# Transformer block: three-branch sparse attention, gated convolution, and gated feed-forward layer

A Trainium2 kernel in Tile, and a series of changes to it. Each change is traced through the code, then its result is given.

The kernel splits fp32 operands into high and low float32r parts and forms each dense product from three matmuls in PSUM. Attention runs as 32 generator units: a unit scores, exponentiates and scales `P` up to `yield "scored"`, and its transposes and value products follow as `pend` while the next unit is scored. Between these steps `fill` draws dense projections from the list `work`, and the convolution taps after the first run on the vector engine. Tiles share slots by tag, with `bufs` slots for each, and semaphores generated from the tracked reads and writes order the engines. From unit 31 on the merged result goes through `w_out`, the feed-forward layer and the final normalisation.

## The inputs

The reference program's inputs, by name, type and shape:

~~~text
x: float32 [1, 512, 1024]
positions: int32 [1, 512]
norm_mix_g: float32 [1024]
w_in: float32 [1024, 6704]
cmp_k_pos: float32 [32, 64]
cmp_k_w1: float32 [2048, 256]
cmp_k_w2: float32 [256, 64]
cmp_v_pos: float32 [32, 64]
cmp_v_w1: float32 [2048, 256]
cmp_v_w2: float32 [256, 64]
conv_w: float32 [31, 1, 1024]
conv_b: float32 [1024]
conv_norm_g: float32 [1024]
conv_norm_b: float32 [1024]
w_conv_out: float32 [1024, 1024]
b_conv_out: float32 [1024]
w_out: float32 [1024, 1024]
norm_ffn_g: float32 [1024]
w_ffn_gate: float32 [1024, 2816]
w_ffn_up: float32 [1024, 2816]
w_ffn_down: float32 [2816, 1024]
norm_final_g: float32 [1024]
~~~

## The kernel

This version passes the check below. Parts that the changes do not touch are left out, as marked.

~~~python
import math
from contextlib import ExitStack
import concourse.bass as bass
import concourse.tile as tile
from concourse import mybir
from concourse._compat import with_exitstack
from concourse.masks import make_identity
F32 = mybir.dt.float32
F32R = mybir.dt.float32r
BF = mybir.dt.bfloat16
I32 = mybir.dt.int32
AF = mybir.ActivationFunctionType
OP = mybir.AluOpType
AX = mybir.AxisListType
PSUM = bass.MemoryType.PSUM
D = 1024
S = 512
KT = D // 128
NT = S // 128
DFF = 2816
FT = DFF // 128
TAPS = 31
NCMP = 32
THETA = 500000.0
EPS = 1e-6
NEG = -1e30
TWO_PI = 2.0 * math.pi
C_Q, C_KC, C_VC, C_KS, C_VS, C_KW, C_VW = 0, 1024, 1280, 1536, 1792, 2048, 2304
C_GN, C_UA, C_UB, C_GA, C_GC = 2560, 2608, 3632, 4656, 5680
# ... lines 30 to 38 left out
):
# ... lines 40 to 42 left out
    cp = ctx.enter_context(tc.tile_pool(name="const", bufs=1))
    wp = ctx.enter_context(tc.tile_pool(name="weights", bufs=6))
    rp = ctx.enter_context(tc.tile_pool(name="res", bufs=2, side="right"))
    apstack = ExitStack()
    ap = apstack.enter_context(tc.tile_pool(name="acts", bufs=16, side="right"))
    psum_a = ExitStack()
    ps = psum_a.enter_context(tc.tile_pool(name="ps", bufs=1, space=PSUM))
    bstack = ExitStack()
    bp = bstack.enter_context(tc.tile_pool(name="mid", bufs=8))
    kp = bstack.enter_context(tc.tile_pool(name="keys", bufs=4))
    astack = ExitStack()
    pa = astack.enter_context(tc.tile_pool(name="att", bufs=1))
    def acts(name, dt=F32):
        return ap.tile([128, S], dt, name=name, tag="A")
    def mid(name, tag="Z"):
        return bp.tile([128, 544 if tag == "Z" else S], F32, name=name, tag=tag)
    phase = {"early": True, "n": 0, "lo_dve": False, "fine": False}
    def dense(name):
        tag = "dense"
        if phase["early"] and phase["lo_dve"]:
            phase["n"] += 1
            tag = ("sc", "dense")[phase["n"] % 2]
        return ps.tile([128, 512], F32, name=name, tag=tag, bufs=2 if tag == "dense" else 3)
    def scp(name):
        return ps.tile([128, 512], F32, name=name, tag="sc", bufs=3)
    def trp(name):
        return ps.tile([128, 512], F32, name=name, tag="tr", bufs=2)
    idn = cp.tile([128, 128], F32, name="idn")
    make_identity(nc, idn)
    idb = cp.tile([128, 128], BF, name="idb")
    nc.vector.tensor_copy(idb, idn)
    ones = cp.tile([128, 128], F32, name="ones")
    nc.vector.memset(ones, 1.0 / D)
    half = cp.tile([128, 4], F32, name="half")
    nc.vector.memset(half, -0.5)
    epsc = cp.tile([128, 1], F32, name="epsc")
    nc.vector.memset(epsc, EPS)
    def rstd_of(ss, n):
        r = cp.tile([128, n], F32, name="rstd", tag="rstd", bufs=4)
        nc.vector.tensor_scalar(r, ss, 1.0 / D, EPS, op0=OP.mult, op1=OP.add)
        nc.gpsimd.tensor_tensor(r, r, half[:, :n], op=OP.pow)
        return r
    warm = cp.tile([128, 1], F32, name="warm")
    nc.scalar.activation(warm, epsc, AF.Square)
    hs = [pa.tile([128, 1056], F32, name=f"x{t}", tag="S4", bufs=4) for t in range(NT)]
    def load_x(t):
        nc.sync.dma_start(hs[t][:, :D], x2[t * 128:(t + 1) * 128, :])
    WG = 2
    def wload_raw(src, k0, nk, c0, ncol):
        pieces = []
        for a in range(0, nk, WG):
            n = min(WG, nk - a)
            raw = wp.tile([128, WG, 256], F32, name="wr", tag="wr", bufs=6)
            r0 = (k0 + a) * 128
            nc.sync.dma_start(raw[:, :n, :ncol],
                              src[r0:r0 + n * 128, c0:c0 + ncol].rearrange("(k p) n -> p k n", p=128))
            pieces.append((raw, n))
        return pieces
    def wload(src, k0, nk, c0, ncol, pieces=None, on_dve=None, tile=None):
        on_dve = phase["lo_dve"] if on_dve is None else on_dve
        eng = nc.vector if on_dve else nc.gpsimd
        tile = tile or (lambda name: wp.tile([128, WG, 256], F32R, name=name, tag=name))
        res = []
        for raw, n in pieces or wload_raw(src, k0, nk, c0, ncol):
            hi, lo = tile("wh"), tile("wl")
            st = n if phase["early"] else min(n, 2)
            for a in range(0, n, st):
                sl = slice(a, min(a + st, n))
                nc.scalar.copy(hi[:, sl, :ncol], raw[:, sl, :ncol])
                eng.tensor_sub(lo[:, sl, :ncol], raw[:, sl, :ncol], hi[:, sl, :ncol].bitcast(F32))
            res += [(hi[:, j, :], lo[:, j, :]) for j in range(n)]
        return res
    def wload_wide(src, k, c0, ncol=512):
        wide = [wp.tile([128, WG, 256], dt, name=n, tag=n, bufs=6 if n == "wr" else None)
                .rearrange("p a b -> p (a b)") for n, dt in (("wr", F32), ("wh", F32R), ("wl", F32R))]
        raw, hi, lo = (w[:, :ncol] for w in wide)
        nc.sync.dma_start(raw, src[k * 128:(k + 1) * 128, c0:c0 + ncol])
        nc.scalar.copy(hi, raw)
        (nc.vector if phase["lo_dve"] else nc.gpsimd).tensor_sub(lo, raw, hi.bitcast(F32))
        return hi, lo
    load_x(0)
    load_x(1)
# ... lines 125 to 127 left out
    vst = pa.tile([48, 128], F32, name="vst", tag="pt", bufs=5)
    vecs = [norm_mix_g, conv_b, conv_norm_g, conv_norm_b, b_conv_out, norm_ffn_g]
    for i, v in enumerate(vecs):
        nc.scalar.dma_start(vst[8 * i:8 * i + 8, :], v.rearrange("(a p) -> a p", p=128))
    pv0 = trp("tvec")
    nc.tensor.transpose(pv0[:, :48], vst, idn[:48, :48])
    vec = cp.tile([128, 6, 8], F32, name="vec")
# ... lines 135 to 139 left out
    def norm_x(ts):
        rs = []
        for t in ts:
            ss = cp.tile([128, 1], F32, name="ss", tag="ss", bufs=4)
            sq = pa.tile([128, D], BF, name="xsq", tag="pt", bufs=5)
            nc.scalar.activation(sq, hs[t][:, :D], AF.Square, accum_out=ss)
            rs.append(rstd_of(ss, 1))
        for j in range(2):
            for t, r in zip(ts, rs):
                h = hs[t][:, 512 * j:512 * j + 512]
                last = nc.vector.tensor_scalar(h, h, r, None, op0=OP.mult)
        return last.ins
    for th in range(2):
        if th == 0:
            scaled = norm_x((0, 1))
        else:
            with tc.issue_after(evac.ins):
                norm_x((2, 3))
        hsl = slice(256 * th, 256 * th + 256)
        for k in range(KT):
            p = trp("hT")
            for j in range(2):
                nc.tensor.transpose(p[:, j * 128:(j + 1) * 128], hs[2 * th + j][:, k * 128:(k + 1) * 128], idn)
            ev = nc.scalar.activation(hT_hi[k][:, hsl], p[:, :256], AF.Copy, scale=g_mix[:, k:k + 1])
            if k == 1:
                evac = ev
            nc.vector.scalar_tensor_tensor(hT_lo[k][:, hsl], p[:, :256], g_mix[:, k:k + 1],
                                           hT_hi[k][:, hsl].bitcast(F32), op0=OP.mult, op1=OP.subtract)
            if th == 0 and k in (1, 4):
                with tc.issue_after(scaled):
                    ws0.append(wload(None, 0, 4, 0, 256, pieces=raw0[len(ws0)], on_dve=True))
    pst = cp.tile([4, 128], I32, name="pst")
    nc.sync.dma_start(pst, positions.rearrange("b (a p) -> (b a) p", p=128))
    cst = pa.tile([124, 2, 128], F32, name="cst", tag="pt", bufs=5)
    nc.sync.dma_start(
        cst, conv_w.rearrange("j o (a p) -> (j o a) p", p=128).rearrange("(u r) p -> r u p", r=124))
    def mm3(o, lh, ll, rh, rl, first, last):
        nc.tensor.matmul(o, lh, rh, start=first, stop=False, skip_group_check=True)
        nc.tensor.matmul(o, lh, rl, start=False, stop=False, skip_group_check=True)
        nc.tensor.matmul(o, ll, rh, start=False, stop=last, skip_group_check=True)
    def chan_g(src, c0, act_hi, act_lo, evac, ncol=256, halves=((0, S),), ws=None):
        nm_ = (ncol + 127) // 128
        given, ws = ws, ws or []
        def part(p, m, kh, kk, n0=0, n1=S):
            wh, wl = ws[kh][kk]
            w = min(128, ncol - 128 * m)
            sl = slice(128 * m, 128 * m + w)
            k = 4 * kh + kk
            mm3(p[:w, n0:n1], wh[:, sl], wl[:, sl], act_hi[k][:, n0:n1], act_lo[k][:, n0:n1],
                k == 0, k == KT - 1)
        fine = phase["fine"]
        if fine:
            ws.append(wload(src, 0, 4, c0, ncol))
            yield 0
        p = [dense("pch") for _ in range(nm_)]
        for n0, n1 in halves:
            for kh in range(2):
                if not fine and not given and n0 == 0:
                    ws.append(wload(src, 4 * kh, 4, c0, ncol))
                for m in range(nm_):
                    if fine and m == 0 and kh == 0:
                        ws.append(wload(src, 4, 4, c0, ncol))
                    for kk in range(4):
                        part(p[m], m, kh, kk, n0, n1)
                        if fine and kk < 3:
                            yield 640
                    if kh and n1 == S:
                        evac(m, p[m])
                    if fine:
                        yield 640
                if not fine:
                    yield 0
# ... lines 212 to 214 left out
        def part(p, u, kh, j, kk):
            wh, wl = ws[kh][kk]
            t = tts[2 * u + j]
            sl = slice(128 * t, 128 * t + 128)
            k = 4 * kh + kk
            mm3(p[:, 256 * j:256 * j + 256], act_hi[k][:, sl], act_lo[k][:, sl], wh, wl,
                k == 0 and j == 0, k == KT - 1)
# ... lines 222 to 243 left out
    def chan(*a, **k):
        for _ in chan_g(*a, **k):
            pass
    def tok(*a, **k):
        for _ in tok_g(*a, **k):
            pass
# ... lines 250 to 252 left out
    cw = cp.tile([128, TAPS, 8], F32, name="cw")
    nc.vector.tensor_scalar(cw.rearrange("p a b -> p (a b)"), pc0[:, :248], 0.5, None, op0=OP.mult)
    psf = cp.tile([4, 128], F32, name="psf")
# ... lines 256 to 258 left out
    post = cp.tile([128, NT], F32, name="post")
    nc.vector.tensor_copy(post, pp0[:, :4])
    inv = cp.tile([128, 8], F32, name="inv")
    for i in range(8):
        nc.vector.memset(inv[:, i:i + 1], float(THETA ** (-(2.0 * i) / 16.0)))
    ang = cp.tile([128, NT, 8], F32, name="ang")
    nc.vector.tensor_tensor(ang, post[:, :, None].to_broadcast([128, NT, 8]),
                            inv[:, None, :].to_broadcast([128, NT, 8]), op=OP.mult)
    MAGIC = 12582912.0
    kq = cp.tile([128, NT, 8], F32, name="kq")
# ... lines 269 to 281 left out
    mdiag = cp.tile([128, 288], BF, name="mdiag")
# ... lines 283 to 288 left out
    for i in range(NT):
        m = mdiag[:, 128:160] if i == 0 else cp.tile([128, NCMP], BF, name=f"mcmp{i}")
# ... lines 291 to 295 left out
    valid = cp.tile([128, 1], F32, name="valid")
# ... lines 297 to 301 left out
    def ub_g(c, **kw):
        def ev(m, p):
            z = zs[2 * c + m]
            nc.vector.memset(z[:, 0:TAPS - 1], 0.0)
            z_done[0] = nc.scalar.activation(z[:, TAPS - 1:TAPS - 1 + S], p, AF.Tanh, scale=0.5).ins
        return chan_g(w_in, C_UB + 256 * c, hT_hi, hT_lo, ev, **kw)
    def ua_g(c):
        def ev(m, p):
            z = zs[2 * c + m][:, TAPS - 1:TAPS - 1 + S]
            nc.vector.scalar_tensor_tensor(z, z, 1.0, p, op0=OP.add, op1=OP.mult)
        return chan_g(w_in, C_UA + 256 * c, hT_hi, hT_lo, ev)
    def run_all(*gens):
        gens = list(gens)
        while gens:
            for g_ in list(gens):
                if next(g_, gens) is gens:
                    gens.remove(g_)
    run_all(ub_g(0, halves=((0, 256), (256, S)), ws=ws0))
    sn = cp.tile([128, NT, 8], F32, name="sn")
    cs = cp.tile([128, NT, 8], F32, name="cs")
# ... lines 322 to 326 left out
    cos2 = cp.tile([128, NT, 2, 8], F32, name="cos2")
    nc.vector.tensor_copy(cos2, cs[:, :, None, :].to_broadcast([128, NT, 2, 8]))
    nsn = cp.tile([128, NT, 8], F32, name="nsn")
# ... lines 330 to 335 left out
    gate = cp.tile([128, NT, 48], F32, name="gate")
    def rope_rows(p, u, nh, dst):
        c2, ns, sp = rope
        pv = p.rearrange("p j (h d) -> p j h d", d=64)
        tb = lambda a, n: a[:, u:u + 2, None, :].to_broadcast([128, 2, nh, n])
        A = pa.tile([128, 2, nh, 16], F32, name="ropeA", tag="ropeA", bufs=1)
        B = pa.tile([128, 2, nh, 16], F32, name="ropeB", tag="ropeB", bufs=1)
        nc.vector.tensor_tensor(A, pv[:, :, :, 0:16], tb(c2, 16), op=OP.mult)
        nc.vector.tensor_tensor(B[:, :, :, 0:8], pv[:, :, :, 8:16], tb(ns, 8), op=OP.mult)
        nc.vector.tensor_tensor(B[:, :, :, 8:16], pv[:, :, :, 0:8], tb(sp, 8), op=OP.mult)
        dst(A, B)
    ktile = [kp.tile([128, 1056], F32R, name=f"kst{g}", tag="K") for g in range(4)]
    def key_blk(j, b):
        o = 544 + 128 * j if b else 128 * (3 - j)
        return slice(o, o + 128)
    def roped_tokens(c0, evT):
        tiles = []
        def ev(u, p):
            kd = pa.tile([128, 2, 4, 64], F32, name="kd", tag="pt", bufs=5)
            nc.scalar.copy(kd[:, :, :, 16:64], p.rearrange("p j (h d) -> p j h d", d=64)[:, :, :, 16:64])
            def dst(A, B):
                nc.vector.tensor_add(kd[:, :, :, 0:16], A, B)
            rope_rows(p, u, 4, dst)
            tiles.append(kd)
# ... lines 360 to 366 left out
    def cmp_raw(c0, roped):
        raw = [pa.tile([128, S], F32, name="kcraw", tag="q", bufs=8) for _ in range(2)]
        def evT(gp, q):
            for gg in range(2):
                v = q[64 * gg:64 * gg + 64, :].rearrange("p (u a) -> p a u", a=2)
                for a in range(2):
                    nc.scalar.copy(raw[gp][64 * a:64 * a + 64, 256 * gg:256 * gg + 256], v[:, a, :])
# ... lines 374 to 377 left out
        def ev(u, p):
            kd = pa.tile([128, 2, 4, 64], F32, name="kd", tag="pt", bufs=5)
            nc.scalar.copy(kd.rearrange("p j h d -> p j (h d)"), p)
            tiles.append(kd)
# ... lines 382 to 389 left out
    def cmp_prep(raw, pos, w2):
        pstg = pa.tile([16, 128], F32, name="pstg", tag="pstg", bufs=1)
# ... lines 392 to 394 left out
        pt = pa.tile([128, 16], F32, name="cpos", tag="cpos", bufs=1)
        nc.vector.tensor_copy(pt, pp[:, :16])
        w2t = pa.tile([128, 2, 64], F32, name="w2t", tag="w2t", bufs=1)
        nc.scalar.dma_start(w2t, w2.rearrange("(k p) n -> p k n", p=128))
        parts = []
        for ab in range(2):
            tmp = rp.tile([128, 1024], F32, name="kctmp", tag="qd")
            hi = pa.tile([128, 1056], F32R, name="kchi", tag="S4", bufs=4)
            lo = pa.tile([128, 1056], F32R, name="kclo", tag="S4", bufs=4)
# ... lines 404 to 414 left out
    def cmp_mlp(prep, w1, res):
        parts, w2t = prep
        hp = ps.tile([128, 512], F32, name="phid", tag="pv", bufs=1)
# ... lines 418 to 427 left out
        hid = pa.tile([128, 256], F32, name="hid", tag="pt", bufs=5)
        nc.scalar.activation(hid, hp[:, :256], AF.Silu)
        res.extend((hid, w2t))
    def hid_T(hid):
        tp = trp("thid")
        for kk in range(2):
            nc.tensor.transpose(tp[:, 128 * kk:128 * kk + 128], hid[:, 128 * kk:128 * kk + 128], idn)
        return tp
    def fin_k(hid, w2t):
        tp = hid_T(hid)
        hT = pa.tile([128, 2, 128], F32, name="hTk", tag="pt", bufs=5)
        nc.vector.tensor_copy(hT.rearrange("p a b -> p (a b)"), tp[:, :256])
        o = trp("pkc")
        for kk in range(2):
            nc.tensor.matmul(o[:64, :128], w2t[:, kk, :], hT[:, kk, :], start=(kk == 0), stop=(kk == 1))
        for g in range(4):
            sl = slice(32 * g, 32 * g + 32)
            nc.scalar.copy(ktile[g][0:64, 512:544], o[:64, sl])
            nc.vector.tensor_sub(ktile[g][64:128, 512:544], o[:64, sl], ktile[g][0:64, 512:544].bitcast(F32))
    vcmp = pa.tile([128, 4, 128], F32R, name="vcmp")
    nc.gpsimd.memset(vcmp.bitcast(F32), 0.0)
    def fin_v(hid, w2t):
        tp = hid_T(hid)
        hT = pa.tile([128, 2, 4, 2, 32], F32, name="hTv", tag="pt", bufs=5)
        tv = tp[:, :256].rearrange("p (k g n) -> p k g n", k=2, g=4)
        for kk in range(2):
            nc.vector.tensor_copy(hT[:, kk], tv[:, kk, :, None, :].to_broadcast([128, 4, 2, 32]))
        o = trp("pvc")
        for g in range(4):
            for kk in range(2):
                nc.tensor.matmul(o[:64, 64 * g:64 * g + 64], hT[:, kk, g].rearrange("p a n -> p (a n)"),
                                 w2t[:, kk, :], start=(kk == 0), stop=(kk == 1))
        ov = o[:64, :256].rearrange("p (g d) -> p g d", d=64)
        nc.scalar.copy(vcmp[0:64, :, 0:64], ov)
        nc.vector.tensor_sub(vcmp[0:64, :, 64:128], ov, vcmp[0:64, :, 0:64].bitcast(F32))
    def keys(c0, b):
        def evT(gp, q):
            for gg in range(2):
                r = slice(64 * gg, 64 * gg + 64)
                r2 = slice(64 - 64 * gg, 128 - 64 * gg)
                K = ktile[2 * gp + gg]
# ... lines 469 to 478 left out
    def values(c0, b):
        vt = pa.tile([128, NT, 4, 2, 64], F32R, name=f"v{b}")
        def ev(u, p):
            for j in range(p.shape[1]):
                pj = p[:, j, :].rearrange("p (g d) -> p g d", d=64)
                nc.scalar.copy(vt[:, u + j, :, 0, :], pj)
                nc.vector.tensor_sub(vt[:, u + j, :, 1, :], pj, vt[:, u + j, :, 0, :].bitcast(F32))
        vals.append(vt)
        if not b:
            return tok_g(w_in, c0, hT_hi, hT_lo, ev)
        return values_gates(ev)
    def values_gates(ev):
        n = 304
        p = [dense("pvg"), dense("pvg"), ps.tile([128, 512], F32, name="pvg", tag="pv", bufs=1), trp("pvg")]
        ws = []
        def part(t, k):
            sl = slice(128 * t, 128 * t + 128)
            mm3(p[t][:, :n], hT_hi[k][:, sl], hT_lo[k][:, sl], *ws[k], k == 0, k == KT - 1)
        for k in range(4):
            ws.append(wload_wide(w_in, k, C_VW, n))
            for t in range(NT):
                part(t, k)
        yield
        for k in range(4, KT):
            ws.append(wload_wide(w_in, k, C_VW, n))
        for t in range(NT):
            for k in range(4, KT):
                part(t, k)
            ev(t, p[t][:, None, 0:256])
            nc.scalar.activation(gate[:, t, :], p[t][:, 256:n], AF.Tanh, scale=0.5)
        nc.vector.tensor_scalar(gate, gate, 0.5, 0.5, op0=OP.mult, op1=OP.add)
        nc.vector.tensor_scalar(gate[:, 0, 0:16], gate[:, 0, 0:16], valid, None, op0=OP.mult)
        yield
    def query_dense(g, qd):
        def ev(u, p):
            d = rp.tile([128, 2, 4, 2, 64], F32, name="qd", tag="qd")
            pv = p.rearrange("p j (h d) -> p j h d", d=64)
            for j in range(2):
                nc.scalar.activation(d[:, j, :, :, 0:64],
                                     pv[:, j, :, None, 0:64].to_broadcast([128, 4, 2, 64]), AF.Copy,
                                     scale=0.125)
            def dst(A, B, eng=nc.vector):
                for j in range(2):
                    eng.tensor_tensor(d[:, j, :, :, 0:16], A[:, j, :, None, :].to_broadcast([128, 4, 2, 16]),
                                      B[:, j, :, None, :].to_broadcast([128, 4, 2, 16]), op=OP.add)
            c2, ns, sp = rope
            tb = lambda a_, n: a_[:, u:u + 2, None, :].to_broadcast([128, 2, 4, n])
            A = pa.tile([128, 2, 4, 16], F32, name="ropeA", tag="ropeA", bufs=1)
            B = pa.tile([128, 2, 4, 16], F32, name="ropeB", tag="ropeB", bufs=1)
            src = d[:, :, :, 0, :]
            nc.gpsimd.tensor_tensor(A, src[:, :, :, 0:16], tb(c2, 16), op=OP.mult)
            nc.gpsimd.tensor_tensor(B[:, :, :, 0:8], src[:, :, :, 8:16], tb(ns, 8), op=OP.mult)
            nc.gpsimd.tensor_tensor(B[:, :, :, 8:16], src[:, :, :, 0:8], tb(sp, 8), op=OP.mult)
            dst(A, B, nc.gpsimd)
            qd.append(d)
        return tok_g(w_in, C_Q + 256 * g, hT_hi, hT_lo, ev)
    def query_split(qd, pr):
        res = []
        for h in (2 * pr, 2 * pr + 1):
            t4 = trp("tq")
            for t in range(NT):
                nc.tensor.transpose(t4[:, 128 * t:128 * t + 128],
                                    qd[t // 2][:, t % 2, h].rearrange("p a d -> p (a d)"), idn)
            hi = pa.tile([128, S], F32R, name="qhi", tag="q", bufs=8)
            lo = pa.tile([128, S], F32R, name="qlo", tag="q", bufs=8)
            nc.scalar.copy(hi, t4)
            nc.vector.tensor_sub(lo, t4, hi.bitcast(F32))
            res.append((hi, lo))
        return res
    raw_k = cmp_raw(C_KC, True)
    raw_v = cmp_raw(C_VC, False)
    vals = []
    run_all(keys(C_KS, 0))
    prep_k = cmp_prep(raw_k, cmp_k_pos, cmp_k_w2)
    run_all(keys(C_KW, 1))
    hid_k, hid_v = [], []
    mk = cmp_mlp(prep_k, cmp_k_w1, hid_k)
    run_all(mk, values(C_VS, 0))
    prep_v = cmp_prep(raw_v, cmp_v_pos, cmp_v_w2)
    run_all(values(C_VW, 1))
    fin_k(*hid_k)
    qds = {0: []}
    mv = cmp_mlp(prep_v, cmp_v_w1, hid_v)
    run_all(mv, query_dense(0, qds[0]))
    pcs = []
    for j in range(2):
        t_ = pa.tile([128, 256], F32R, name=f"pc{j}")
# ... lines 566 to 568 left out
    def unit(g, qs, i, m, pr):
        tsl = slice(128 * i, 128 * i + 128)
        Dn = cp.tile([128, 3, 2], F32, name="Dn", tag="Dn", bufs=3)
# ... lines 572 to 577 left out
        elif i < 3:
            banks = [(s0, 544, [(sblk.start, sblk.stop, dg), (512, 544, mcmp[i])], [(1, s0, 512), (0, 512, 544)]),
                     (544, w1, [(wblk.start, wblk.stop, dg)], [(2, 544, w1)])]
        else:
            banks = [(0, 512, [(0, 128, dg)], [(1, 0, 512)]),
                     (544, 1056, [(wblk.start, wblk.stop, dg)], [(2, 544, 1056)]),
                     (512, 544, [(512, 544, mcmp[i])], [(0, 512, 544)])]
        for hh in range(2):
            qh, ql = qs[hh]
            K = ktile[g]
            nm = cp.tile([128, 3], F32, name="nm", tag="nm", bufs=4)
            P = pa.tile([128, 1056], F32, name="P", tag="S4", bufs=4)
            for (a, e, masks, branches) in banks:
                sc = scp("sc")
                nc.tensor.matmul(sc[:, :e - a], qh[:, tsl], K[:, a:e], start=True, stop=False)
                nc.tensor.matmul(sc[:, :e - a], ql[:, tsl], K[:, a:e], start=False, stop=False)
                for mi, (ma_, me, mt) in enumerate(masks):
                    nc.tensor.matmul(sc[:, ma_ - a:me - a], idb, mt, start=False, stop=(mi == len(masks) - 1))
                for (b, ba, be) in branches:
                    nc.vector.tensor_reduce(out=nm[:, b:b + 1], in_=sc[:, ba - a:be - a], axis=AX.X, op=OP.max,
                                            negate=True)
                for (b, ba, be) in branches:
                    nc.scalar.activation(P[:, ba:be], sc[:, ba - a:be - a], AF.Exp, bias=nm[:, b:b + 1],
                                         accum_out=Dn[:, b, hh:hh + 1])
                if (a, e) == banks[-1][:2]:
                    Ps.append(P)
                if (hh, a, e) != (1,) + banks[-1][:2]:
                    yield
        R = cp.tile([128, 3, 2], F32, name="R", tag="R", bufs=3)
        nc.vector.reciprocal(R.rearrange("p a b -> p (a b)"), Dn.rearrange("p a b -> p (a b)"))
        h0 = 4 * g + 2 * pr
        gv = gate[:, i, :].rearrange("p (b h) -> p b h", b=3)[:, :, h0:h0 + 2]
        nc.vector.tensor_mul(R, R, gv)
        for hh in range(2):
            P = Ps[hh]
            for (b, ba, be) in ((1, s0, 512), (2, 544, w1), (0, 512, 544)):
                nc.scalar.activation(P[:, ba:be], P[:, ba:be], AF.Copy, scale=R[:, b, hh:hh + 1])
        yield "scored"
        pv = ps.tile([128, 256], F32, name="pv", tag="pv", bufs=1)
        def spread(j):
            t4 = trp("tP")
            for b in range(2):
                for hh in range(2):
                    nc.tensor.transpose(t4[:, 256 * b + 128 * hh:256 * b + 128 * hh + 128], Ps[hh][:, key_blk(j, b)], idn)
            ph = pa.tile([128, S], F32R, name="pth", tag="pt", bufs=5)
            pl = pa.tile([128, S], F32R, name="ptl", tag="pt", bufs=5)
            nc.scalar.copy(ph, t4)
            nc.vector.tensor_sub(pl, t4, ph.bitcast(F32))
            return ph, pl
        def spread_c():
            t4 = trp("tPc")
            for hh in range(2):
                nc.tensor.transpose(t4[:32, 128 * hh:128 * hh + 128], Ps[hh][:, 512:544], idn)
            pc = pcs[cnt[0] % 2]
            cnt[0] += 1
            nc.scalar.copy(pc[0:32, :], t4[:32, :256])
            nc.vector.tensor_sub(pc[32:64, :], t4[:32, :256], pc[0:32, :].bitcast(F32))
            return pc
        pp = spread(0)
        yield
        for j in range(i + 1):
            ph, pl = pp
            pp = spread(j + 1) if j < i else spread_c()
            for b in range(2):
                lh = vals[b][:, j, g].rearrange("p a d -> p (a d)")
                nc.tensor.matmul(pv, lh, ph[:, 256 * b:256 * b + 256], start=(j == 0 and b == 0), stop=False)
                nc.tensor.matmul(pv, lh, pl[:, 256 * b:256 * b + 256], start=False, stop=False)
            yield
        pc = pp
        nc.tensor.matmul(pv, vcmp[:, g, :], pc, start=False, stop=True)
        att = pa.tile([128, 128], F32, name="att", tag="att", bufs=2)
        tmp = pa.tile([64, 256], F32, name="pvt", tag="pvt", bufs=1)
        nc.scalar.copy(tmp, pv[64:128, :])
        for hh in range(2):
            nc.vector.tensor_add(att[64 * hh:64 * hh + 64, :], pv[0:64, 128 * hh:128 * hh + 128],
                                 tmp[:, 128 * hh:128 * hh + 128])
        if 8 * g + 4 * pr + i >= 16:
            nc.vector.scalar_tensor_tensor(m[:, tsl], m[:, tsl], 1.0, att, op0=OP.add, op1=OP.mult)
        else:
            nc.gpsimd.tensor_mul(m[:, tsl], m[:, tsl], att)
            nc.gpsimd.tensor_add(m[:, tsl], m[:, tsl], att)
    def tanh_tiles(c0, dst):
        def ev(m, p):
            nc.scalar.activation(dst[m], p, AF.Tanh, scale=0.5)
        return chan_g(w_in, c0, hT_hi, hT_lo, ev)
    cts = [None] * 8
    def conv_pair(c0, step=TAPS):
        for c in (c0, c0 + 1):
            cts[c] = mid(f"ct{c}", "C")
        acc = [scp("cacc") for _ in range(2)] if c0 < 6 else cts[6:8]
        for j in range(TAPS):
            if j and j % step == 0:
                yield
            for c in (c0, c0 + 1):
                z, a = zs[c], acc[c - c0]
                if j == 0:
                    nc.scalar.activation(a, z[:, 0:S], AF.Identity, scale=cw[:, 0, c:c + 1], bias=cb[:, c:c + 1])
                else:
                    nc.vector.scalar_tensor_tensor(cts[c] if j == TAPS - 1 else a, z[:, j:j + S], cw[:, j, c:c + 1],
                                                   a, op0=OP.mult, op1=OP.add)
    norm = {}
    stages = [14, 16, 17, 20, 21]
    def conv_norm(stage):
        cc = [c[:, :S] for c in cts]
        if stage == 0:
            acc = pa.tile([128, S], F32, name="acc", tag="acc", bufs=1)
            nc.gpsimd.tensor_add(acc, cc[0], cc[1])
            for c in range(2, 8):
                nc.gpsimd.tensor_add(acc, acc, cc[c])
            norm["sum"] = acc
        elif stage == 1:
            p = trp("pstat")
            nc.tensor.matmul(p, ones, norm["sum"], start=True, stop=True)
            mean = pa.tile([128, S], F32, name="mean", tag="acc", bufs=1)
            nc.scalar.copy(mean, p)
            for c in range(8):
                nc.vector.tensor_sub(cc[c], cc[c], mean)
        elif stage == 2:
            acc = pa.tile([128, S], F32, name="acc2", tag="acc", bufs=1)
            nc.scalar.activation(acc, cc[0], AF.Square)
            for c in range(1, 8):
                sq = pa.tile([128, S], F32, name="sq", tag="pt", bufs=5)
                nc.scalar.activation(sq, cc[c], AF.Square)
                nc.gpsimd.tensor_add(acc, acc, sq)
            norm["sum"] = acc
        elif stage == 3:
            p = trp("pvar")
            nc.tensor.matmul(p, ones, norm["sum"], start=True, stop=True)
            rs = pa.tile([128, S], F32, name="rs", tag="acc", bufs=1)
            nc.scalar.activation(rs, p, AF.Sqrt, bias=epsc)
            nc.vector.reciprocal(rs, rs)
            norm["rs"] = rs
        elif stage == 4:
            for c in range(8):
                nc.vector.tensor_mul(cc[c], cc[c], norm["rs"])
            for c in range(8):
                nc.scalar.activation(cc[c], cc[c], AF.Silu, scale=lng[:, c:c + 1], bias=lnb[:, c:c + 1])
    ma, gcs = [], []
    phase["early"] = False
    def gc_g(dst):
        n = len(gcs)
        gcs.extend(dst)
        def ev(m, p):
            nc.scalar.activation(dst[m], p, AF.Tanh, scale=0.5)
            nc.scalar.activation(dst[m], dst[m], AF.Copy, bias=1.0)
        return chan_g(w_in, C_GC + 128 * n, hT_hi, hT_lo, ev)
    def gc_key():
        kt_ = kp.tile([128, 1056], F32, name="gc", tag="K")
        return gc_g([kt_[:, 0:512], kt_[:, 512:1024]])
    def ga_g(g):
        gts[g] = [mid("gt") for _ in range(2)]
        return tanh_tiles(C_GA + 256 * g, [t_[:, :S] for t_ in gts[g]])
    y_hi, y_lo = [], []
    def y_split():
        for c in range(8):
            cc = cts[c][:, :S]
            hi, lo = acts(f"yh{c}", F32R), acts(f"yl{c}", F32R)
            nc.scalar.copy(hi, cc)
            nc.vector.tensor_sub(lo, cc, hi.bitcast(F32))
            y_hi.append(hi)
            y_lo.append(lo)
    def conv_out_g(c):
        def ev(m, p):
            ch = 2 * c + m
            cv = cts[ch][:, :S]
            nc.vector.scalar_tensor_tensor(cv, p, bco[:, ch:ch + 1], gcs[ch], op0=OP.add, op1=OP.mult)
        return chan_g(w_conv_out, 256 * c, y_hi, y_lo, ev)
    m_hi, m_lo = [None] * 8, [None] * 8
    def merge(ch, halves=(0, 1)):
        if m_hi[ch] is None:
            m_hi[ch], m_lo[ch] = acts(f"mhi{ch}", F32R), acts(f"mlo{ch}", F32R)
        sl = slice(256 * halves[0], 256 * halves[-1] + 256)
        cv = cts[ch][:, sl]
        nc.vector.tensor_add(cv, cv, ma[ch][:, sl])
        nc.scalar.copy(m_hi[ch][:, sl], cv)
        nc.vector.tensor_sub(m_lo[ch][:, sl], cv, m_hi[ch][:, sl].bitcast(F32))
    x1 = [None] * NT
    def load_x1(t, pool, tag):
        x1[t] = pool.tile([128, D], F32, name=f"x1_{t}", tag=tag, bufs=2)
        nc.sync.dma_start(x1[t], x2[t * 128:(t + 1) * 128, :])
    def w_out_g(th, c):
        fine = phase["fine"]
        ws = [wload_wide(w_out, k, 512 * c) for k in range(4)]
        yield 0
        p = [dense("ptk") for _ in range(2)]
        for kh in range(2):
            if kh == 0:
                ws += [wload_wide(w_out, k, 512 * c) for k in range(4, KT)]
            for j in range(2):
                t = 2 * th + j
                sl = slice(128 * t, 128 * t + 128)
                for kk in range(4):
                    k = 4 * kh + kk
                    mm3(p[j], m_hi[k][:, sl], m_lo[k][:, sl], *ws[k], k == 0, k == KT - 1)
                    if fine and (kk, kh) != (3, 1):
                        yield 640
                if kh:
                    xs = x1[t][:, 512 * c:512 * c + 512]
                    nc.vector.scalar_tensor_tensor(xs, p[j], 0.5, xs, op0=OP.mult, op1=OP.add)
                    if fine:
                        yield 640
    gts = {}
    run_all(conv_pair(0))
    run_all(ga_g(0))
    qs = {(0, 0): query_split(qds[0], 0)}
    fin_v(*hid_v)
    qs[0, 1] = query_split(qds[0], 1)
    run_all(conv_pair(2), conv_pair(4))
    last_conv = None
    work = []
    debt = [0.0]
    def fill(ns):
        debt[0] += ns
        while work and debt[0] > 0:
            c = next(work[0], None)
            if c is None:
                work.pop(0)
            elif c:
                debt[0] -= c
    def fill_until(gen):
        while gen in work:
            c = next(work[0], None)
            if c is None:
                work.pop(0)
            elif c:
                debt[0] -= c
    phase["fine"] = True
    pend = iter(())
    need = []
    for n in range(32):
        g, pr, i = n // 8, n // 4 % 2, n % 4
        if n % 8 == 0:
            for g_ in need:
                fill_until(g_)
            if g < 3:
                qds[g + 1] = []
                need = [query_dense(g + 1, qds[g + 1]), ga_g(g + 1)]
                work += ([ub_g(3), ua_g(3)] if g == 0 else []) + need
            if g == 0:
                gx = bp.tile([128, 1024], F32, name="gx", tag="gx", bufs=1)
                work.append(gc_g([gx[:, 0:512], gx[:, 512:1024]]))
            else:
                work.append(gc_key())
            if g:
                qs[g, 0] = query_split(qds[g], 0)
        if i == 0:
            ma.append(gts[g][pr])
        cur = unit(g, qs[g, pr], i, ma[-1], pr)
        na, nc_ = (2, 4, 4, 6)[i], ((n - 1) % 4 + 3 if n else 0)
        f = 520 if n < 24 else 800
        for gen, steps in ((cur, na), (pend, nc_)):
            for _ in range(steps):
                next(gen, None)
                fill(f)
        pend = cur
        if n == 24:
            fill_until(work[-1] if work else None)
            y_split()
            work += [conv_out_g(c) for c in range(4)]
        if n == 25:
            qs[3, 1] = query_split(qds[3], 1)
            for t in range(2):
                load_x1(t, rp, "qd")
        elif g and n % 8 == 1:
            qs[g, 1] = query_split(qds[g], 1)
        if n == 29:
            while work:
                fill_until(work[-1])
            for ch in range(7):
                merge(ch)
        if n == 30:
            merge(7, (0,))
            phase["lo_dve"] = True
            work += [w_out_g(0, c) for c in range(2)]
        if n >= 6:
            if n == 6:
                last_conv = conv_pair(6, 4)
            next(last_conv, None)
        if n in stages:
            conv_norm(stages.index(n))
    for _ in pend:
        fill(800)
    while work:
        fill_until(work[-1])
    phase["fine"] = False
    merge(7, (1,))
    astack.close()
    bstack.close()
    phase["lo_dve"] = True
    phase["early"] = True
    hp = ctx.enter_context(tc.tile_pool(name="hid", bufs=16))
    for t in range(2, NT):
        load_x1(t, hp, "x1")
    h2_hi = [hp.tile([128, S], F32R, name=f"h2hi{k}", tag="H") for k in range(KT)]
    h2_lo = [hp.tile([128, S], F32R, name=f"h2lo{k}", tag="H") for k in range(KT)]
    def h2_norm(th, hh):
        for t, h in zip((2 * th, 2 * th + 1), hh):
            ss = cp.tile([128, 1], F32, name="ss", tag="ss", bufs=4)
            nc.scalar.activation(h, x1[t], AF.Square, accum_out=ss)
            r = rstd_of(ss, 1)
            nc.vector.tensor_scalar(h, x1[t], r, None, op0=OP.mult)
    def h2_T(th, hh):
        for k in range(KT):
            p = trp("th2")
            for j in range(2):
                nc.tensor.transpose(p[:, 128 * j:128 * j + 128], hh[j][:, 128 * k:128 * k + 128], idn)
            sl = slice(256 * th, 256 * th + 256)
            nc.scalar.activation(h2_hi[k][:, sl], p[:, :256], AF.Copy, scale=g_ffn[:, k:k + 1])
            nc.vector.scalar_tensor_tensor(h2_lo[k][:, sl], p[:, :256], g_ffn[:, k:k + 1],
                                           h2_hi[k][:, sl].bitcast(F32), op0=OP.mult, op1=OP.subtract)
    hh = [hp.tile([128, D], F32, name="h2", tag="h2", bufs=2) for j in range(2)]
    h2_norm(0, hh)
    run_all(w_out_g(1, 0))
    h2_T(0, hh)
    run_all(w_out_g(1, 1))
    apstack.close()
    fp = ctx.enter_context(tc.tile_pool(name="ffn", bufs=1))
    a_hi = [fp.tile([128, S], F32R, name=f"ahi{f}") for f in range(FT)]
    a_lo = [fp.tile([128, S], F32R, name=f"alo{f}") for f in range(FT)]
    hh = [hp.tile([128, D], F32, name="h2", tag="h2", bufs=2) for j in range(2)]
    h2_norm(1, hh)
    gfin = fp.tile([128, D], F32, name="gfin")
    nc.gpsimd.dma_start(gfin, norm_final_g[None, :].to_broadcast([128, D]))
    def ffn_chunk(c, n0, n1):
        sgs = []
        def ev_g(m, p):
            s_ = fp.tile([128, S], F32, name="sil", tag="sil", bufs=3)
            nc.scalar.activation(s_[:, n0:n1], p[:, n0:n1], AF.Silu)
            sgs.append(s_)
        def ev_u(m, p):
            f = 2 * c + m
            s_ = sgs[m][:, n0:n1]
            nc.vector.tensor_mul(s_, p[:, n0:n1], s_)
            nc.scalar.copy(a_hi[f][:, n0:n1], s_)
            nc.vector.tensor_sub(a_lo[f][:, n0:n1], s_, a_hi[f][:, n0:n1].bitcast(F32))
        for src, ev in ((w_ffn_gate, ev_g), (w_ffn_up, ev_u)):
            p = [dense("pf") for _ in range(2)]
            for kh in range(2):
                ws = wload(src, 4 * kh, 4, 256 * c, 256)
# ... lines 917 to 924 left out
    ffn_chunk(0, 0, 256)
    h2_T(1, hh)
    ffn_chunk(0, 256, 512)
    for c in range(1, DFF // 256):
        ffn_chunk(c, 0, 512)
    sums = fp.tile([128, NT, 3], F32, name="sums")
    def out_piece(t, j, c0, c1, o):
        xs = x1[t][:, c0:c1]
        nc.vector.tensor_add(xs, o, xs)
        sq = fp.tile([128, 512], BF, name="sqf", tag="sqf", bufs=2)
        nc.scalar.activation(sq[:, :c1 - c0], xs, AF.Square, accum_out=sums[:, t, j:j + 1])
    pd = [dense("pd") for _ in range(NT)]
    for k in range(FT):
        wh, wl = wload_wide(w_ffn_down, k, 0)
# ... lines 939 to 941 left out
    for t in range(NT):
        out_piece(t, 0, 0, 512, pd[t])
    pd = [dense("pd") for _ in range(2)]
    for k0 in range(0, FT, 4):
        nk = min(4, FT - k0)
        ws = wload(w_ffn_down, k0, nk, 512, 256)
        for t in range(NT):
            o = pd[t // 2][:, 256 * (t % 2):256 * (t % 2) + 256]
            sl = slice(128 * t, 128 * t + 128)
            for kk in range(nk):
                k = k0 + kk
                mm3(o, a_hi[k][:, sl], a_lo[k][:, sl], *ws[kk],
                    k == 0 and t % 2 == 0, k == FT - 1)
    for t in range(NT):
        out_piece(t, 1, 512, 768, pd[t // 2][:, 256 * (t % 2):256 * (t % 2) + 256])
    nw = 6 * WG
    wk = wload(w_ffn_down, 0, nw, 768, 256)
    for k0 in range(nw, FT, WG):
        wk += wload(w_ffn_down, k0, min(WG, FT - k0), 768, 256, tile=lambda name: hp.tile(
            [128, S], F32R, name=name, tag="H").rearrange("p (k n) -> p k n", k=2))
    s01 = fp.tile([128, NT], F32, name="s01")
    for t in range(NT):
        nc.vector.tensor_tensor(s01[:, t:t + 1], sums[:, t, 0:1], sums[:, t, 1:2], op=OP.add)
        nc.vector.tensor_scalar(s01[:, t:t + 1], s01[:, t:t + 1], 1.0 / D, EPS, op0=OP.mult, op1=OP.add)
        nc.vector.tensor_mul(x1[t][:, 0:768], x1[t][:, 0:768], gfin[:, 0:768])
    for t in range(NT):
        o = dense("pd")[:, :256]
        sl = slice(128 * t, 128 * t + 128)
        for k in range(FT):
            mm3(o, a_hi[k][:, sl], a_lo[k][:, sl], wk[k][0], wk[k][1], k == 0, k == FT - 1)
        out_piece(t, 2, 768, 1024, o)
        r = cp.tile([128, 1], F32, name="rstd", tag="rstd", bufs=4)
        nc.vector.tensor_scalar(r, sums[:, t, 2:3], 1.0 / D, s01[:, t:t + 1], op0=OP.mult, op1=OP.add)
        nc.gpsimd.tensor_tensor(r, r, half[:, :1], op=OP.pow)
        xt, rows = x1[t], slice(t * 128, (t + 1) * 128)
        nc.vector.tensor_scalar(xt[:, 0:512], xt[:, 0:512], r, None, op0=OP.mult)
        nc.sync.dma_start(o2[rows, 0:512], xt[:, 0:512])
        nc.scalar.activation(xt[:, 512:768], xt[:, 512:768], AF.Copy, scale=r)
# ... lines 980 to 983 left out
_INS = ['x', 'positions', 'norm_mix_g', 'w_in', 'cmp_k_pos', 'cmp_k_w1', 'cmp_k_w2', 'cmp_v_pos', 'cmp_v_w1',
        'cmp_v_w2', 'conv_w', 'conv_b', 'conv_norm_g', 'conv_norm_b', 'w_conv_out', 'b_conv_out', 'w_out',
        'norm_ffn_g', 'w_ffn_gate', 'w_ffn_up', 'w_ffn_down', 'norm_final_g']
_OUTS = [((1, 512, 1024), 'float32')]
def kernel(**inputs):
# ... lines 989 to 993 left out
    for name in _INS:
        a = _np.ascontiguousarray(_np.asarray(inputs[name]))
        arrays[f"in_{name}_dram"] = a
        args.append(nc.dram_tensor(f"in_{name}_dram", a.shape, mybir.dt.from_np(a.dtype), kind="ExternalInput").ap())
    for i, (shape, dtype) in enumerate(_OUTS):
        dt = mybir.dt.from_np(_np.dtype(dtype))
        args.append(nc.dram_tensor(f"out_{i}_dram", shape, dt, kind="ExternalOutput").ap())
# ... lines 1001 to 1005 left out
~~~

## The check

Each version is built for the chip and then run in the instruction-level simulator with its race detector on. The run must end, and the outputs must be finite and agree with the reference within bounds. A version can fail by a data race (a PSUM bank conflict among them), a semaphore race, a deadlock, NaN or inf, wrong values, a read of memory that it has not written, or a refusal by the build. The simulator fills memory that was never written with NaN and refuses most reads of bytes that still belong to an earlier tile. Tile gives a tile its slot at its first write; tiles of one tag take their slots in the order in which the code first writes them, while other ready work may be reordered; a deadlock over slots is found when the kernel is built.

## Change 1, to the kernel above

~~~diff
--- before.py
+++ after.py
@@ -611,7 +611,7 @@
         for hh in range(2):
             P = Ps[hh]
             for (b, ba, be) in ((1, s0, 512), (2, 544, w1), (0, 512, 544)):
-                nc.scalar.activation(P[:, ba:be], P[:, ba:be], AF.Copy, scale=R[:, b, hh:hh + 1])
+                nc.vector.tensor_scalar(P[:, ba:be], P[:, ba:be], R[:, b, hh:hh + 1], None, op0=OP.mult)
         yield "scored"
         pv = ps.tile([128, 256], F32, name="pv", tag="pv", bufs=1)
         def spread(j):
@@ -801,6 +801,9 @@
                 work.pop(0)
             elif c:
                 debt[0] -= c
+    def mixed(a, na, b, nb):
+        steps = [((2 * k + 1) * nb, a) for k in range(na)] + [((2 * k + 1) * na, b) for k in range(nb)]
+        return [g_ for _, g_ in sorted(steps, key=lambda s: s[0])]
     phase["fine"] = True
     pend = iter(())
     need = []
@@ -825,10 +828,9 @@
         cur = unit(g, qs[g, pr], i, ma[-1], pr)
         na, nc_ = (2, 4, 4, 6)[i], ((n - 1) % 4 + 3 if n else 0)
         f = 520 if n < 24 else 800
-        for gen, steps in ((cur, na), (pend, nc_)):
-            for _ in range(steps):
-                next(gen, None)
-                fill(f)
+        for gen in mixed(cur, na, pend, nc_):
+            next(gen, None)
+            fill(f)
         pend = cur
         if n == 24:
             fill_until(work[-1] if work else None)
~~~

The change moves the three softmax scalings of `P` in `unit` from `nc.scalar` to `nc.vector.tensor_scalar`, and interleaves the steps of `cur` and `pend` through `mixed`. Two things are to be checked: whether `mixed` advances each generator exactly `na` and `nc_` times, so that `cur` stops at "scored" and `pend` ends, and whether the interleaved first writes of tags "S4", "pt" and "pv" always find a slot.

`mixed` builds `na` entries for `cur` and `nc_` for `pend` and sorts on the first field alone, so each generator comes back exactly that often. A unit with `i` 1 or 2 has two banks for each of two heads: three plain yields and `yield "scored"`, four steps. With `i` 3 there are three banks and six steps. After "scored" a unit yields once after `spread(0)`, `i + 1` times in its loop, and ends on one further step. That is `i + 3`, which `(n - 1) % 4 + 3` gives for the previous unit.

Up to "scored", `cur` first writes "sc", "S4" and small statistics tiles, while `pend` first writes "tr", "pt", "pv", "pvt" and "att". The order within each tag is therefore unchanged. Of four "S4" slots, `pend` holds two. The two for `cur` come from the unit before `pend`, whose transposes were issued one pass earlier. In "pt", `spread(j + 1)` makes four live tiles of five. "pv" is last read in the final step of `pend`. Every slot wait points back in the code, so each finds its slot.

Verdict: it passes the check.

Result: the version passed the check.

## Change 2, on top of change 1

~~~diff
--- before.py
+++ after.py
@@ -1,3 +1,4 @@
+import itertools
 import math
 from contextlib import ExitStack
 import concourse.bass as bass
@@ -62,9 +63,9 @@
         if phase["early"] and phase["lo_dve"]:
             phase["n"] += 1
             tag = ("sc", "dense")[phase["n"] % 2]
-        return ps.tile([128, 512], F32, name=name, tag=tag, bufs=2 if tag == "dense" else 3)
+        return ps.tile([128, 512], F32, name=name, tag=tag, bufs=2)
     def scp(name):
-        return ps.tile([128, 512], F32, name=name, tag="sc", bufs=3)
+        return ps.tile([128, 512], F32, name=name, tag="sc", bufs=2)
     def trp(name):
         return ps.tile([128, 512], F32, name=name, tag="tr", bufs=2)
     idn = cp.tile([128, 128], F32, name="idn")
@@ -661,22 +662,22 @@
             nc.scalar.activation(dst[m], p, AF.Tanh, scale=0.5)
         return chan_g(w_in, c0, hT_hi, hT_lo, ev)
     cts = [None] * 8
-    def conv_pair(c0, step=TAPS):
-        for c in (c0, c0 + 1):
+    def conv_taps(chans):
+        acc = {}
+        for k, c in enumerate(chans):
             cts[c] = mid(f"ct{c}", "C")
-        acc = [scp("cacc") for _ in range(2)] if c0 < 6 else cts[6:8]
+            acc[c] = ps.tile([128, 512], F32, name="cacc", tag="cv", bufs=1) if k == 0 else scp("cacc")
         for j in range(TAPS):
-            if j and j % step == 0:
-                yield
-            for c in (c0, c0 + 1):
-                z, a = zs[c], acc[c - c0]
+            for c in chans:
+                z, a = zs[c], acc[c]
                 if j == 0:
                     nc.scalar.activation(a, z[:, 0:S], AF.Identity, scale=cw[:, 0, c:c + 1], bias=cb[:, c:c + 1])
                 else:
                     nc.vector.scalar_tensor_tensor(cts[c] if j == TAPS - 1 else a, z[:, j:j + S], cw[:, j, c:c + 1],
                                                    a, op0=OP.mult, op1=OP.add)
+                yield 0
     norm = {}
-    stages = [14, 16, 17, 20, 21]
+    stages = [16, 17, 18, 20, 21]
     def conv_norm(stage):
         cc = [c[:, :S] for c in cts]
         if stage == 0:
@@ -777,13 +778,13 @@
                     if fine:
                         yield 640
     gts = {}
-    run_all(conv_pair(0))
+    run_all(conv_taps((0, 1)))
     run_all(ga_g(0))
     qs = {(0, 0): query_split(qds[0], 0)}
     fin_v(*hid_v)
     qs[0, 1] = query_split(qds[0], 1)
-    run_all(conv_pair(2), conv_pair(4))
-    last_conv = None
+    run_all(conv_taps((2, 3)))
+    taps = itertools.chain(*(conv_taps((c,)) for c in range(4, 8)))
     work = []
     debt = [0.0]
     def fill(ns):
@@ -830,6 +831,7 @@
         f = 520 if n < 24 else 800
         for gen in mixed(cur, na, pend, nc_):
             next(gen, None)
+            next(taps, None)
             fill(f)
         pend = cur
         if n == 24:
@@ -851,10 +853,6 @@
             merge(7, (0,))
             phase["lo_dve"] = True
             work += [w_out_g(0, c) for c in range(2)]
-        if n >= 6:
-            if n == 6:
-                last_conv = conv_pair(6, 4)
-            next(last_conv, None)
         if n in stages:
             conv_norm(stages.index(n))
     for _ in pend:
~~~

The change replaces `conv_pair` with `conv_taps`, gives one accumulator its own PSUM tag "cv", cuts "sc" to two buffers, and advances channels 4 to 7 one tap per unit step. Two things are to be checked: whether `taps` has written all of `cts` before `conv_norm(0)` at unit 16, and whether each `zs` tile is written before its taps and read by them before a "gt" tile takes its slot.

`itertools.chain` runs four generators of 31 taps, one tap a call, 124 in all. A unit makes `na + nc_` calls: 2, 7, 8 and 11 in units 0 to 3, then 8, 7, 8 and 11 in each later four. The sums are 28 after unit 3, 62 after unit 7, 96 after unit 11 and 130 after unit 15. Tap 124 thus precedes unit 16, and all of `cts` is written before `conv_norm(0)`. The "cv" accumulators follow one another in one buffer, and 2 + 2 + 2 + 1 + 1 buffers fill the eight PSUM banks.

The version it starts from reads `zs[4]` and `zs[5]` ahead of the loop, so their writers stand earlier. `zs[6]` and `zs[7]` come from `ub_g(3)` and `ua_g(3)`, which head `work` and are drained at the latest by `fill_until` at unit 8; channel 6 begins with call 63, in unit 8. Channels 4 and 5 end with call 62, before `ga_g(2)` is made at unit 8. Channels 6 and 7 end in unit 15, before `ga_g(3)` at unit 16. Each "gt" waits on taps already issued.

Verdict: it passes the check.

Result: the version passed the check.

## Change 3, on top of change 2

~~~diff
--- before.py
+++ after.py
@@ -612,7 +612,10 @@
         for hh in range(2):
             P = Ps[hh]
             for (b, ba, be) in ((1, s0, 512), (2, 544, w1), (0, 512, 544)):
-                nc.vector.tensor_scalar(P[:, ba:be], P[:, ba:be], R[:, b, hh:hh + 1], None, op0=OP.mult)
+                if b:
+                    nc.scalar.activation(P[:, ba:be], P[:, ba:be], AF.Copy, scale=R[:, b, hh:hh + 1])
+                else:
+                    nc.vector.tensor_scalar(P[:, ba:be], P[:, ba:be], R[:, b, hh:hh + 1], None, op0=OP.mult)
         yield "scored"
         pv = ps.tile([128, 256], F32, name="pv", tag="pv", bufs=1)
         def spread(j):
@@ -677,7 +680,7 @@
                                                    a, op0=OP.mult, op1=OP.add)
                 yield 0
     norm = {}
-    stages = [16, 17, 18, 20, 21]
+    stages = [14, 16, 17, 20, 21]
     def conv_norm(stage):
         cc = [c[:, :S] for c in cts]
         if stage == 0:
@@ -854,6 +857,8 @@
             phase["lo_dve"] = True
             work += [w_out_g(0, c) for c in range(2)]
         if n in stages:
+            for _ in taps:
+                pass
             conv_norm(stages.index(n))
     for _ in pend:
         fill(800)
~~~

The change returns two of the three scalings of `P` to the scalar engine, starts the `conv_norm` stages at unit 14, and exhausts `taps` before each stage. Two things are to be checked: whether the loop over `taps` issues every remaining tap into `cts` before `conv_norm(0)` reads them, and whether the ranges of `P` scaled by the two engines are disjoint and complete before the transposes.

Each `next(taps, None)` issues one tap, and 31 taps for each of channels 4 to 7 make 124. The calls made are 28 through unit 3, 62 through unit 7 and 96 through unit 11. Units 12, 13 and 14 add 8, 7 and 8, which gives 119. Five taps of channel 7 remain, 26 to 30, and the last of them is the one that writes `cts[7]`. `for _ in taps:` at unit 14 issues those five, directly before `conv_norm(0)`. Its add of `cc[7]` then follows a recorded write and waits for it. Afterwards the chain is empty, and later `next(taps, None)` calls return `None`.

The tuples give columns `s0` to 512 and 544 to `w1` to the scalar engine and 512 to 544 to the vector engine, which do not overlap. All six products of a unit are issued before `yield "scored"`, and the transposes of `Ps[hh]` after it. Those reads depend on the writes of either engine, so each range is scaled before it is transposed.

Verdict: it passes the check.

Result: the version passed the check.

## Change 4, on top of change 2

~~~diff
--- before.py
+++ after.py
@@ -612,7 +612,10 @@
         for hh in range(2):
             P = Ps[hh]
             for (b, ba, be) in ((1, s0, 512), (2, 544, w1), (0, 512, 544)):
-                nc.vector.tensor_scalar(P[:, ba:be], P[:, ba:be], R[:, b, hh:hh + 1], None, op0=OP.mult)
+                if b:
+                    nc.scalar.activation(P[:, ba:be], P[:, ba:be], AF.Copy, scale=R[:, b, hh:hh + 1])
+                else:
+                    nc.vector.tensor_scalar(P[:, ba:be], P[:, ba:be], R[:, b, hh:hh + 1], None, op0=OP.mult)
         yield "scored"
         pv = ps.tile([128, 256], F32, name="pv", tag="pv", bufs=1)
         def spread(j):
@@ -854,6 +857,8 @@
             phase["lo_dve"] = True
             work += [w_out_g(0, c) for c in range(2)]
         if n in stages:
+            for _ in taps:
+                pass
             conv_norm(stages.index(n))
     for _ in pend:
         fill(800)
~~~

The change returns two of the three scalings of `P` to the scalar engine and exhausts `taps` before each `conv_norm` stage, with the stage list unchanged. Two things are to be checked: whether exhausting `taps` there leaves every tile of `cts` complete and the later `next(taps, None)` calls harmless, and whether both engines' scalings of `P` are ordered before the transposes that read it.

The chain holds 4 x 31 = 124 taps, and the unit steps call it 2 + 7 + 8 + 11 = 28 times in units 0 to 3 and 8 + 7 + 8 + 11 = 34 times in each later four. Through unit 15 that is 28 + 3 x 34 = 130 calls. All taps are thus issued before unit 16, the first entry of `stages`, and each of `cts[4]` to `cts[7]` has had its write at `j == TAPS - 1`. `for _ in taps:` there finds an empty chain. The later `next(taps, None)` calls take the default `None` and issue nothing.

For `P`, `if b:` sends columns `s0` to 512 and 544 to `w1` to the scalar engine and leaves 512 to 544 to the vector engine. Each product reads its column of `R`, which depends on all the exponentials through `Dn`. The products precede `yield "scored"`; the transposes in `spread` and `spread_c` come after and read the same tile. Tracked read-after-write edges to both engines order them.

Verdict: it passes the check.

Result: the version passed the check.

## Change 5, to the kernel above

~~~diff
--- before.py
+++ after.py
@@ -675,6 +675,7 @@
                 else:
                     nc.vector.scalar_tensor_tensor(cts[c] if j == TAPS - 1 else a, z[:, j:j + S], cw[:, j, c:c + 1],
                                                    a, op0=OP.mult, op1=OP.add)
+                yield 0
     norm = {}
     stages = [14, 16, 17, 20, 21]
     def conv_norm(stage):
~~~

The change adds a `yield 0` after every tap of every channel in `conv_pair`. Two things are to be checked: whether the single `next(last_conv, None)` per unit from unit 6 finishes channels 6 and 7 before `conv_norm(0)` at unit 14, and whether the accumulators of `conv_pair(2)` and `conv_pair(4)`, now alternated by `run_all`, can get their slots from the three "sc" buffers.

With `step` 4 and the added yield, `conv_pair(6, 4)` has 62 + 7 yields, and units 6 to 31 make 26 calls. At unit 14 only taps 0 to 3 are issued, so `conv_norm(0)` would sum wrong values; the build ends before any run. Tap 8 of channel 6 falls at unit 24, after `y_split()`. The last reads of `zs[6]` and `zs[7]` fall at units 30 and 31.

The alternated pairs want four accumulators of three "sc" buffers. The fourth waits, but the other three need only their own `zs` to finish, so no circle forms.

It forms in "Z". `gts[0]` to `gts[2]` keep six of eight slots until `merge`; `zs[6]` and `zs[7]` keep two. The tanh into `gts[3]` waits for their taps. Tap 8 rewrites `cts[6]`, so it waits for `nc.scalar.copy(hi, cc)`. That needs an "A" slot, and all 16 hold the eight `hT_hi` and eight `hT_lo` tiles, allocated in lines left out, which the `gc_key()` matmuls have yet to read. Those wait for two "dense" slots, held by the accumulators of `ga_g(3)` until that tanh reads them.

Verdict: it deadlocks.

Result: the version deadlocked.

~~~text
DeadlockException: Deadlock detected!
Tile pch_5718 (needed by I-5732, InstMatmult from kernel.py::177) is waiting for a slot of tag 'dense' of pool 'ps' (bufs=2); all of that tag's slots are held by pch_5439, pch_5440.
Tile gt_4606 (needed by I-5626, InstActivation from kernel.py::661) is waiting for a slot of tag 'Z' of pool 'mid' (bufs=8); all of that tag's slots are held by gt_2248, gt_2249, gt_2511, gt_2512, gt_3540, gt_3541, z_335, z_336.
Tile wh_5927 (needed by I-5929, InstTensorCopy from kernel.py::111) is waiting for a slot of tag 'wh' (without tag= or offset=, a tile's tag is its name) of pool 'weights' (bufs=6); all of that tag's slots are held by wh_5710, wh_5714, wh_5724, wh_5728, wh_5913, wh_5917.
[cut]
~~~

## Change 6, to the kernel above

~~~diff
--- before.py
+++ after.py
@@ -62,9 +62,9 @@
         if phase["early"] and phase["lo_dve"]:
             phase["n"] += 1
             tag = ("sc", "dense")[phase["n"] % 2]
-        return ps.tile([128, 512], F32, name=name, tag=tag, bufs=2 if tag == "dense" else 3)
+        return ps.tile([128, 512], F32, name=name, tag=tag, bufs=2)
     def scp(name):
-        return ps.tile([128, 512], F32, name=name, tag="sc", bufs=3)
+        return ps.tile([128, 512], F32, name=name, tag="sc", bufs=2)
     def trp(name):
         return ps.tile([128, 512], F32, name=name, tag="tr", bufs=2)
     idn = cp.tile([128, 128], F32, name="idn")
~~~

The change lowers the buffer count of the PSUM tag "sc" from three to two, in both `dense` and `scp`. Two things are to be checked: whether `run_all(conv_pair(2), conv_pair(4))` never needs more than two live "sc" accumulators at once, and whether the four `pd` tiles that `dense` spreads over "sc" and "dense" fit in two buffers of each.

These two calls take the default `step=TAPS`, 31, and `j` stops at 30, so `j % step == 0` never holds for `j` above 0 and the generator does not yield. The first `next` in `run_all` issues all 62 taps of channels 2 and 3. Their two "sc" accumulators are last read at tap 30, which writes `cts[c]`; only then do channels 4 and 5 first write theirs. Two are live at once. In `unit`, each `scp("sc")` tile is reduced and exponentiated before the next bank's tile, so a wait for the one two banks back points to earlier code.

`dense` uses "sc" only when `early` and `lo_dve` are both set, which is so after the attention units. There `phase["n"]` goes up by one at each call and picks the tag by its parity. Four consecutive calls for `pd` therefore take two "dense" and two "sc" slots, exactly the buffers of each. The next pair of `pd` tiles is first written after `out_piece` has read all four. Both tags have enough slots.

Verdict: it passes the check.

Result: the version passed the check.

## Change 7, on top of change 2

~~~diff
--- before.py
+++ after.py
@@ -677,7 +677,7 @@
                                                    a, op0=OP.mult, op1=OP.add)
                 yield 0
     norm = {}
-    stages = [16, 17, 18, 20, 21]
+    stages = [14, 16, 17, 20, 21]
     def conv_norm(stage):
         cc = [c[:, :S] for c in cts]
         if stage == 0:
~~~

The change moves the first three `conv_norm` stages earlier, from units 16, 17 and 18 to 14, 16 and 17. Two things are to be checked: whether the `next(taps, None)` calls made through unit 14 suffice to issue all 124 taps of channels 4 to 7 before `conv_norm(0)` reads `cts`, and whether the "acc" and "pt" slots used by the stages are free at the new units.

Each `next(taps, None)` issues one tap, and channels 4 to 7 have 4 x 31 = 124. A unit makes `na + nc_` calls: 2, 7, 8 and 11 in units 0 to 3, then 8, 7, 8 and 11 in each later four. The sums are 28 after unit 3, 62 after unit 7 and 96 after unit 11. Units 12, 13 and 14 bring 104, 111 and 119. Five taps of channel 7, numbers 26 to 30, are still unissued at the end of unit 14.

Until then channel 7 accumulates in the PSUM tile "cacc"; `cts[c] if j == TAPS - 1 else a` writes `cts[7]` only at tap 30. `conv_norm(0)` at unit 14 ends with the add of `cc[7]`. No write of that tile stands before this read, so nothing can order it, and the read meets memory that was never written.

The "acc" and "pt" slots do not decide: `acc` is the first tile of its tag, and stage 0 uses no "pt" tile.

Verdict: it reads memory that it has not written, or goes out of bounds.

Result: the version read memory that it had not written, or went out of bounds.

~~~text
RuntimeError: Attempt to read data for sbuf tensor ct7_4007 (id: 601) accessed memory that's uninitialized
~~~

## Change 8, to the kernel above

~~~diff
--- before.py
+++ after.py
@@ -675,8 +675,9 @@
                 else:
                     nc.vector.scalar_tensor_tensor(cts[c] if j == TAPS - 1 else a, z[:, j:j + S], cw[:, j, c:c + 1],
                                                    a, op0=OP.mult, op1=OP.add)
+                yield 0
     norm = {}
-    stages = [14, 16, 17, 20, 21]
+    stages = [16, 17, 18, 20, 21]
     def conv_norm(stage):
         cc = [c[:, :S] for c in cts]
         if stage == 0:
~~~

The change adds a `yield 0` after every tap in `conv_pair` and moves the first three `conv_norm` stages to units 16, 17 and 18. Two things are to be checked: whether one `next(last_conv, None)` per unit from unit 6 completes `cts[6]` and `cts[7]` before `conv_norm(0)`, and whether the alternated accumulators of `conv_pair(2)` and `conv_pair(4)` can share three "sc" buffers.

`conv_pair(6, 4)` now has 62 + 7 yields, and units 6 to 31 give 26 calls. Eleven are made through unit 16, two for each of taps 0 to 4 and one that issues nothing. `conv_norm(0)` would sum five taps of 31, a second fault, but only a run could show it. Tap 8 of channel 6 is issued at unit 24 behind `y_split()`, and `zs[6]` and `zs[7]` are read up to units 30 and 31.

Four alternated accumulators share three "sc" buffers. Three of them finish from their own `zs` alone, and the fourth then gets a slot.

"Z" has eight slots: six for `gts[0]` to `gts[2]`, which `merge` still has to read, and two for `zs[6]` and `zs[7]`. The tanh into `gts[3]` therefore needs the late taps. Tap 8 overwrites `cts[6]` and must follow `nc.scalar.copy(hi, cc)`, whose tile needs one of 16 "A" slots. The `hT` tiles, allocated in lines left out, hold them all until the `gc_key()` matmuls finish. Those need a "dense" slot, and both belong to `ga_g(3)` accumulators awaiting the same tanh. The circle is closed.

Verdict: it deadlocks.

Result: the version deadlocked.

~~~text
DeadlockException: Deadlock detected!
Tile gt_4598 (needed by I-5626, InstActivation from kernel.py::661) is waiting for a slot of tag 'Z' of pool 'mid' (bufs=8); all of that tag's slots are held by gt_2248, gt_2249, gt_2511, gt_2512, gt_3540, gt_3541, z_335, z_336.
Tile pch_5718 (needed by I-5732, InstMatmult from kernel.py::177) is waiting for a slot of tag 'dense' of pool 'ps' (bufs=2); all of that tag's slots are held by pch_5439, pch_5440.
Tile wh_5927 (needed by I-5929, InstTensorCopy from kernel.py::111) is waiting for a slot of tag 'wh' (without tag= or offset=, a tile's tag is its name) of pool 'weights' (bufs=6); all of that tag's slots are held by wh_5710, wh_5714, wh_5724, wh_5728, wh_5913, wh_5917.
[cut]
~~~
